# A change to a kernel

A Trainium2 kernel in Tile. Each change is traced through the code before it is run; then its result is given, and at the end why.

## The inputs

From the reference program:

~~~python
D_MODEL = 1024
BATCH = 1
SEQ = 1024
DEPTH = 1
ATT_HEADS = 16
ATT_KV_HEADS = 2
ATT_HEAD_DIM = 64
ATT_WIDTH = ATT_HEADS * ATT_HEAD_DIM
KV_WIDTH = ATT_KV_HEADS * ATT_HEAD_DIM
WINDOW = 128
ATT_BLOCK = 128
REL_BUCKETS = 32
REL_MAX_DIST = 128
SG_GROUPS = 8
SG_CHUNK = 128
SG_WIDTH = 1024
SG_GROUP_DIM = SG_WIDTH // SG_GROUPS
SSM_WIDTH = 2 * D_MODEL
SSM_HEAD_DIM = 64
SSM_HEADS = SSM_WIDTH // SSM_HEAD_DIM
SSM_GROUPS = 4
SSM_STATE = 128
SSM_CONV = 4
SSM_CHUNK = 128
SSM_CONV_DIM = SSM_WIDTH + 2 * SSM_GROUPS * SSM_STATE
N_BRANCHES = 3
IN_SIZES = (ATT_WIDTH, KV_WIDTH, KV_WIDTH, ATT_WIDTH,
            SG_WIDTH, SG_WIDTH, SG_WIDTH,
            SSM_WIDTH, SSM_CONV_DIM, SSM_HEADS,
            N_BRANCHES * D_MODEL)
IN_COLS = sum(IN_SIZES)
EPS = 1e-6
kernel_name = "hybrid_swa_sgu_ssd_gated_merge"
_first_inputs = setup_inputs
_narrow_inputs = setup_inputs
~~~

The reference program's inputs, by name, type and shape:

~~~text
x: float32 [1, 1024, 1024]
w_in: float32 [1, 1024, 13600]
norm_pre: float32 [1, 1024]
norm_post: float32 [1, 1024]
rel_bias: float32 [32, 16]
att_sinks: float32 [1, 16]
sg_ln_g: float32 [1, 1024]
sg_ln_b: float32 [1, 1024]
sg_w: float32 [1, 8, 128, 128]
sg_b: float32 [1, 8, 128]
ssm_conv_w: float32 [1, 4, 3072]
ssm_conv_b: float32 [1, 3072]
ssm_dt_bias: float32 [1, 32]
ssm_a_log: float32 [1, 32]
ssm_d: float32 [1, 32]
ssm_norm_g: float32 [1, 2048]
w_br_att: float32 [1, 1024, 1024]
w_br_sg: float32 [1, 1024, 1024]
w_br_ssm: float32 [1, 2048, 1024]
w_out: float32 [1, 1024, 1024]
~~~

## The kernel

This version passes the check below. Parts that the changes do not touch are left out, as marked.

~~~python
import math
from contextlib import ExitStack
import numpy as np
import concourse.bass as bass
import concourse.tile as tile
from concourse import mybir
from concourse.masks import make_identity
from concourse._compat import with_exitstack
F32 = mybir.dt.float32
F32R = mybir.dt.float32r
AF = mybir.ActivationFunctionType
ALU = mybir.AluOpType
AX = mybir.AxisListType
PSUM = bass.MemoryType.PSUM
DRAM = bass.MemoryType.DRAM
P = 128
S = 1024
D = 1024
NB = S // P
# ... lines 20 to 22 left out
NGATE = 2
NPY = 2
OFF = {}
_o = 0
for _n, _w in (("q", 1024), ("k", 128), ("v", 128), ("za", 1024), ("u", 1024), ("vs", 1024),
               ("zs", 1024), ("zm", 2048), ("x", 2048), ("B", 512), ("C", 512), ("dt", 32),
# ... lines 29 to 32 left out
def hybrid_kernel(ctx, tc, t, out):
    nc = tc.nc
    V, A, G, T = nc.vector, nc.scalar, nc.gpsimd, nc.tensor
    ctx.enter_context(tc.manual_schedule(engines={mybir.EngineType.PE}))
    const = ctx.enter_context(tc.tile_pool(name="const", bufs=1))
    dram = ctx.enter_context(tc.tile_pool(name="dram", bufs=1, space=DRAM))
# ... lines 39 to 45 stand in the diff
    make_identity(nc, ident)
    mhalf_row = const.tile([P, 64], F32, name="mhalf_row")
    mhalf = mhalf_row[:, 0:1]
    V.memset(mhalf, -0.5)
    V.memset(mhalf_row[:, 1:2], 1.0)
    one = mhalf_row[:, 1:2]
    dsk, ng, bcv = mhalf_row[:, 2:18], mhalf_row[:, 18:34], mhalf_row[:, 34:58]
    bst = const.tile([P, NB, 4, 8], F32, name="bst")
    ssum = const.tile([P, 32], F32, name="ssum")
    acs, etot, dth, edec = (const.tile([P, NB, 32], F32, name=nm) for nm in ("acs", "etot", "dth", "edec"))
    y_dr = dram.tile([32, P, S], F32, name="y_dr")
    gate_dr = dram.tile([24, P, S], F32, name="gate_dr")
    acs_dr = dram.tile([2 * P, P], F32, name="acs_dr")
    v_dr = dram.tile([P, NB, P], F32, name="v_dr")
    vs_dr = dram.tile([P, NB, D], F32, name="vs_dr")
# ... lines 61 to 66 stand in the diff
        V.tensor_scalar(dst, src, scale, EPS, op0=ALU.mult, op1=ALU.add)
        G.tensor_tensor(dst, dst, mhalf, op=ALU.pow)
    def load_w(src, pool=wp, bufs=3, eng=V):
        n = src.shape[-1]
        raw = pool.tile([P, n], F32, name="raw", tag="raw", bufs=bufs)
        nc.sync.dma_start(out=raw, in_=src)
        hi = pool.tile([P, n], F32R, name="whi", tag="whi", bufs=bufs)
        lo = pool.tile([P, n], F32R, name="wlo", tag="wlo", bufs=bufs)
        A.copy(hi, raw)
        eng.tensor_tensor(lo, raw, hi.bitcast(F32), op=ALU.subtract)
        return hi, lo
    def ct_unit(src, rhs, evac, cuts=(KT,)):
        def run(ws):
            whi, wlo = ws[0]
            acc = {}
            for k1, half in [(k1, half) for k1 in cuts for half in range(2)]:
                k0 = ([0] + list(cuts))[list(cuts).index(k1)]
                if k0 == 0:
                    acc[half] = psum(ps_mm, "mm")
                ps = acc[half]
                for kt in range(k0, k1):
                    ks = slice(kt * P, (kt + 1) * P)
                    T.matmul(ps, lhsT=whi[:, ks], rhs=rhs(0, kt, half), start=kt == 0, stop=False)
                    T.matmul(ps, lhsT=whi[:, ks], rhs=rhs(1, kt, half), start=False, stop=False)
                    T.matmul(ps, lhsT=wlo[:, ks], rhs=rhs(0, kt, half), start=False, stop=kt == KT - 1)
                if k1 == KT:
                    evac(half, ps)
                yield 5.2 * (k1 - k0) / KT
        return [src], run
    def tc_unit(srcs, lhs, evac, n, mid=None, lead=False):
        def run(ws):
            per = KT // len(ws)
            acc = {}
            plan = [(tt, 0, KT) for tt in range(NB)]
            if lead:
                plan = [(tt, 0, KT - 1) for tt in range(3)] + [(tt, KT - 1, KT) for tt in range(3)] + plan[3:]
            for tt, k0, k1 in plan:
                if k0 == 0:
                    acc[tt] = psum(ps_mm, "mm")
                o = acc[tt][:, :n]
                for kt in range(k0, k1):
                    if mid is not None and kt == KT // 2:
                        mid(tt)
                    whi, wlo = ws[kt // per]
                    ks = slice((kt % per) * n, (kt % per) * n + n)
                    T.matmul(o, lhsT=lhs(0, kt, tt), rhs=whi[:, ks], start=kt == 0, stop=False)
                    T.matmul(o, lhsT=lhs(1, kt, tt), rhs=whi[:, ks], start=False, stop=False)
                    T.matmul(o, lhsT=lhs(0, kt, tt), rhs=wlo[:, ks], start=False, stop=kt == KT - 1)
                if k1 == KT:
                    evac(tt, o)
                yield 2.6 * (k1 - k0) / KT
        return srcs, run
    class Stream:
        def __init__(self):
            self.units, self.loaded, self.cur, self.debt = [], None, None, 0.0
        def add(self, *units):
            self.units.extend(units)
        def _load(self):
            srcs, run = self.units.pop(0)
            return run([load_w(s) for s in srcs])
        def _step(self):
            while True:
                if self.cur is None:
                    if self.loaded is None:
                        if not self.units:
                            return None
                        self.loaded = self._load()
                    self.cur, self.loaded = self.loaded, None
                if self.loaded is None and self.units:
                    self.loaded = self._load()
                c = next(self.cur, None)
                if c is not None:
                    return c
                self.cur = None
        def fill(self, us):
            self.debt += us
            while self.debt > 1.3:
                c = self._step()
                if c is None:
# ... lines 146 to 148 left out
        def drain(self):
            while self._step() is not None:
                pass
            self.debt = 0.0
    st = Stream()
    class PairStream:
# ... lines 155 to 198 stand in the diff
                return None
# ... lines 200 to 212 stand in the diff
                T.matmul(o, lhsT=hi[:, ks], rhs=h0, start=kt == 0, stop=False)
# ... lines 214 to 220 stand in the diff
                if x is o:
                    eng.tensor_tensor(d, d, o, op=op)
                else:
                    eng.tensor_tensor(d, x, d, op=op)
                self.units[u][1](b, t[name])
            if i == 0:
                A.copy(tmp("s1"), o)
            elif i == 1:
                t["u2"] = self.pool.tile([P, 512], F32, name="tu", bufs=1)
                V.tensor_tensor(t["u2"], t["s1"][:, 4:], o, op=ALU.add)
            elif i == 2:
                A.copy(tmp("s5"), o)
                G.tensor_tensor(tmp("u4"), t["u2"], t["s5"][:, 4:], op=ALU.add)
            elif i == 3:
                V.tensor_tensor(tmp("u3"), t["u2"], o, op=ALU.add)
                block(22, G, "s5", t["u3"][:, 4:])
            elif i == 4:
                block(12, V, "u4", o)
            elif i == 5:
# ... lines 240 to 247 stand in the diff
                self._step()
    ph1 = ExitStack()
    edge = ph1.enter_context(tc.tile_pool(name="edge", bufs=1, side="right"))
    wcv = edge.tile([P, 120], F32, name="wcv")[:, 0:96].rearrange("p (t k) -> p t k", k=4)
    hp = ph1.enter_context(tc.tile_pool(name="hp", bufs=1, side="right"))
    hB = {(i, j): [hp.tile([P, 4, 512], F32R, name=f"h{i}{j}{part}") for part in range(2)]
# ... lines 254 to 258 left out
    vsp = tc.tile_pool(name="vsp", bufs=1)
    vsp_open = ExitStack()
    vsp = vsp_open.enter_context(vsp)
    def gate_unit(i):
        def evac(half, ps):
            for f in range(2):
                gt = vsp.tile([P, 256], F32, name="vst", bufs=3)
                A.activation(gt, ps[:, f * 256:(f + 1) * 256], AF.Tanh, scale=0.5)
                c0 = half * 512 + f * 256
                nc.sync.dma_start(out=gate_dr[i, :, c0:c0 + 256], in_=gt)
        return ct_unit(t["w_gate"][i], h_ct, evac)
    def vs_unit(qd):
        def evac(tt, o):
            vt = vsp.tile([P, 256], F32, name="vst", bufs=3)
            A.copy(vt, o)
            V.bn_stats(bst[:, tt, qd, 0:6], o)
            nc.sync.dma_start(out=vs_dr[:, tt, qd * 256:(qd + 1) * 256], in_=vt)
        return tc_unit([t["w_vs"][qd - 1][i] for i in range(2)], h_tc, evac, 256)
    def silu2(dst, ps):
        A.activation(dst, ps, AF.Tanh, scale=0.5)
        V.scalar_tensor_tensor(dst, dst, 1.0, ps, op0=ALU.add, op1=ALU.mult)
    if True:
        with tc.tile_pool(name="xp", bufs=1) as xp:
            gpre = xp.tile([P, D], F32, name="gpre")
            dtr = xp.tile([P, NB, 32], F32, name="dtr")
            dtb = xp.tile([P, 32], F32, name="dtb")
            alog = xp.tile([P, 32], F32, name="alog")
            def load_x(tt):
                xt = xp.tile([P, D], F32, name="xt", bufs=2)
                for i in range(1 if tt else 2):
                    f = slice(i * 512, (i + 1) * 512) if tt == 0 else slice(0, D)
                    nc.sync.dma_start(out=xt[:, f], in_=t["x"][tt * P:(tt + 1) * P, f])
                return xt
            def norm(tt, xt):
                sq = xp.tile([P, D], mybir.dt.bfloat16, name="sq", bufs=1)
                ss = xp.tile([P, 2], F32, name="ss", bufs=2)
# ... lines 295 to 305 left out
            def flip(tt, hh):
                for i in range(2):
# ... lines 308 to 311 left out
                    src = ps.rearrange("p (k s) -> p k s", k=4)
# ... lines 313 to 343 left out
            _, run = tc_unit(None, h_tc, first_evac, 416, mid=first_pre)
# ... lines 345 to 405 left out
    with ExitStack() as es:
        ac = es.enter_context(tc.tile_pool(name="ac", bufs=1, reuse_waits="tile"))
# ... lines 408 to 419 left out
        def q_unit(pr):
            def evac(half, ps):
                if half == 0:
                    qs[pr] = [ac.tile([P, S], F32R, name=f"q{i}", bufs=2) for i in range(2)]
                fs = slice(half * 512, (half + 1) * 512)
                for i in range(2):
                    r = slice(i * 64, (i + 1) * 64)
                    o = slice(64 - i * 64, 128 - i * 64)
                    q = qs[pr][i]
                    A.activation(q[r, fs], ps[r], AF.Copy, scale=0.125)
                    V.scalar_tensor_tensor(q[o, fs], ps[r], 0.125, q[r, fs].bitcast(F32),
                                           op0=ALU.mult, op1=ALU.subtract)
            return ct_unit(t["w_q"][pr], h_ct, evac)
        def za_unit(pr):
            def evac(half, ps):
                if half == 0:
                    za[pr] = ac.tile([P, S], F32, name="za", bufs=2)
                silu2(za[pr][:, half * 512:(half + 1) * 512], ps)
# ... lines 438 to 441 left out
        bias = ac.tile([P, 16, P], F32, name="bias")
# ... lines 443 to 447 left out
        G.affine_select(own, own, pattern=[[0, 2], [-1, P]], compare_op=ALU.is_ge, fill=0.0, base=0,
                        channel_multiplier=1)
# ... lines 450 to 512 left out
        def att_values(n):
# ... lines 514 to 516 left out
            po = psum(ps_ac, "ac")
            for bb in range(2):
                b = b0 + bb
                o = po[:, bb * 256:(bb + 1) * 256]
                ops = [(b, parts[0][0]), (b, parts[1][0])]
# ... lines 522 to 526 left out
            lo = ac.tile([64, 512], F32, name="lo", bufs=1)
# ... lines 528 to 538 left out
        for n in range(32 + 3):
            if n < 32:
                att_scores(n)
                if n % 4 == 0:
                    if n // 4 + 1 < 8:
                        st.add(q_unit(n // 4 + 1), za_unit(n // 4 + 1))
                    else:
                        st.add(*[vs_unit(qd) for qd in range(2, 4)], *[gate_unit(i) for i in range(NGATE)])
# ... lines 547 to 554 left out
    es7 = ExitStack()
    sop = es7.enter_context(tc.tile_pool(name="sop", bufs=1, side="right", reuse_waits="tile"))
    s2, s1, s4 = ([sop.tile([P, 4, 512], F32R, name=f"S{i}{part}") for part in range(2)] for i in (2, 1, 4))
    blocks = [hB[0, 0], s2, s1, hB[1, 0], s4, hB[1, 1], hB[0, 1]]
    def split(to, kt, src):
        hi, lo = (x[:, kt, :] for x in to)
        A.copy(hi, src)
        V.tensor_tensor(lo, src, hi.bitcast(F32), op=ALU.subtract)
    with tc.tile_pool(name="bp", bufs=1, reuse_waits="tile") as bp:
        made = []
        for kt in range(5):
            if kt < 4:
# ... lines 567 to 572 left out
                G.tensor_tensor(x1, r[1, 0], r[1, 1], op=ALU.add)
                G.tensor_tensor(x2, x1, r[0, 0], op=ALU.subtract)
                G.tensor_tensor(x3, r[0, 0], r[1, 0], op=ALU.subtract)
                G.tensor_tensor(x4, r[0, 1], x2, op=ALU.subtract)
                made.append((x1, x2, x3, x4))
            st.fill(10.4)
            if kt > 0:
                x1, x2, _, x4 = made[kt - 1]
                for to, x in ((s1, x1), (s2, x2), (s4, x4)):
                    split(to, kt - 1, x)
        st.drain()
        for kt in range(4):
            split(hB[1, 0], kt, made[kt][2])
    vsp_open.close()
# ... lines 587 to 592 stand in the diff
            d = d[:, 4:]
            A.activation(d, d, AF.Tanh, scale=0.5)
            i, half = NGATE + 2 * n + b % 10 - 1, b // 10 - 1
            nc.sync.dma_start(out=gate_dr[i, :, half * 512:(half + 1) * 512], in_=d)
        return [t["w_gp"][n][k] for k in range(2)], evac
    def chunks(dr, g, half, j):
        return dr[g, half * 4:(half + 1) * 4, :, j, :].rearrange("c p l -> p c l")
# ... lines 600 to 623 stand in the diff
                store(bc_dr, g, half, k, body)
        def evac(b, d):
            half, k = b // 10 - 1, b % 10 - 1
            if half == 1:
                held[k] = d
                return
# ... lines 630 to 780 stand in the diff
        nc.sync.dma_start(out=rs_dr, in_=rt)
    with ExitStack() as es:
        gp = es.enter_context(tc.tile_pool(name="gp", bufs=1, reuse_waits="tile"))
        lng = gp.tile([P, 8], F32, name="lng")
        lnb = gp.tile([P, 8], F32, name="lnb")
        mv = gp.tile([P, NB, 2], F32, name="mv")
        rsv = gp.tile([P, NB], F32, name="rsv")
        ones = gp.tile([P, P], F32, name="ones")
        V.memset(ones, 1.0)
        nc.sync.dma_start(out=lng, in_=t["ln_g"])
        nc.sync.dma_start(out=lnb, in_=t["ln_b"])
        for c in range(NB):
# ... lines 793 to 812 stand in the diff
            nc.sync.dma_start(out=vg, in_=vs_dr[:, :, gs])
            w = gp.tile([P, P], F32, name="sgw", bufs=2)
            nc.sync.dma_start(out=w, in_=t["sg_wT"][:, g, :])
            bb = gp.tile([P, P], F32, name="sgb", bufs=2)
            bcast_load(bb, t["sg_b"][gs])
# ... lines 818 to 826 stand in the diff
            for half in range(2):
                pm = psum(ps_ac, "ac")
                for j in range(4):
                    T.matmul(pm[:, j * P:(j + 1) * P], lhsT=vg[:, half * 4 + j, :], rhs=w, start=True, stop=True)
                yt = gp.tile([P, 4, P], F32, name="yts", bufs=2)
# ... lines 832 to 852 stand in the diff
    def slot(n):
        if n in spare:
            return spare.pop(n)
        k = n % 12
        return [(py if k < NPY else pz).tile([P, S], F32R, name=f"y{i}", tag=f"y{i}_{k}") for i in range(2)]
    rsb = {}
    def load_y(n, eng=V):
        raw = (py if n % 4 < 2 else pz).tile([P, S], F32, name=f"yraw{n % 4 // 2}", bufs=2)
        nc.sync.dma_start(out=raw, in_=y_dr[n])
        if n < 16:
            if n % 4 == 0:
                rsb[0] = py.tile([P, S], F32, name="rsb", bufs=1)
                bcast_load(rsb[0], rs_dr[n // 4 * 8:n // 4 * 8 + 8, :].rearrange("c l -> (c l)"))
            G.tensor_tensor(raw, raw, rsb[0], op=ALU.mult)
        hi, lo = slot(n)
        A.copy(hi, raw)
        eng.tensor_tensor(lo, raw, hi.bitcast(F32), op=ALU.subtract)
        return hi, lo
    ys, pools, merged = {}, [], []
    def br_unit(un, dd):
        gi = (2, 2, 0, 1)[un]
        gt = {}
        def rhs(part, kt, half):
            return ys[un * 8 + kt][part][:, half * 512:(half + 1) * 512]
        def evac(half, ps):
            if half == 0:
                gt[0] = pools[0].tile([P, S], F32, name="gld", bufs=2)
                nc.sync.dma_start(out=gt[0], in_=gate_dr[gi * 8 + dd])
            fs = slice(half * 512, (half + 1) * 512)
            m = merged[dd][:, fs]
            if un == 0:
                V.scalar_tensor_tensor(m, gt[0][:, fs], 1.0, ps, op0=ALU.add, op1=ALU.mult)
            else:
                tm = pools[0].tile([P, 512], F32, name="tm", bufs=2)
                V.scalar_tensor_tensor(tm, gt[0][:, fs], 1.0, ps, op0=ALU.add, op1=ALU.mult)
                V.tensor_tensor(m, m, tm, op=ALU.add)
        return ct_unit(t["w_br"][un * 8 + dd], rhs, evac, (2, 4, 5, 6, 7, KT) if un == dd == 0 else (KT,))
# ... lines 890 to 893 left out
    st.loaded = st._load()
# ... lines 895 to 897 left out
    pz = ctx.enter_context(tc.tile_pool(name="pz", bufs=1, reuse_waits="tile"))
# ... lines 899 to 913 left out
    for kt in range(KT):
        hi, lo = slot(32 + kt)
        A.activation(hi, merged[kt], AF.Copy, scale=0.5)
        V.scalar_tensor_tensor(lo, merged[kt], 0.5, hi.bitcast(F32), op0=ALU.mult, op1=ALU.subtract)
# ... lines 918 to 923 left out
    def o_unit(qd):
        def evac(tt, o):
            cs = slice(qd * 256, (qd + 1) * 256)
            sq = pz.tile([P, 256], F32, name="sqo", bufs=1)
            A.activation(sq, o, AF.Square, accum_out=ssq[:, tt, qd:qd + 1])
            V.tensor_tensor(merged[tt][:, cs], o, gpost[:, cs], op=ALU.mult)
            if qd < 3:
                return
            xt = py.tile([P, D], F32, name="xt2", tag="yraw0", bufs=2)
            nc.sync.dma_start(out=xt, in_=t["x"][tt * P:(tt + 1) * P, :])
            rs = pz.tile([P, 1], F32, name="rso", bufs=2)
            V.tensor_reduce(rs, ssq[:, tt, :], axis=AX.X, op=ALU.add)
            rsqrt(rs, rs, 1.0 / D)
            for i in range(2 if tt == NB - 1 else 1):
                f = slice(i * 512, (i + 1) * 512) if tt == NB - 1 else slice(0, D)
                V.scalar_tensor_tensor(merged[tt][:, f], merged[tt][:, f], rs, xt[:, f],
                                       op0=ALU.mult, op1=ALU.add)
                nc.sync.dma_start(out=out[tt * P:(tt + 1) * P, f], in_=merged[tt][:, f])
# ... lines 942 to 948 left out
def _layout(inp):
# ... lines 950 to 972 left out
    zu = np.stack([cols(OFF["zs"], 1024).reshape(D, 8, P), cols(OFF["u"], 1024).reshape(D, 8, P)], 2)
# ... lines 974 to 1009 left out
~~~

## The check

Each version is built for the chip and then run in the instruction-level simulator with its race detector on. The run must end, and the outputs must be finite and agree with the reference within bounds. A version can fail by a data race, a semaphore race, a deadlock, NaN or inf, wrong values, a read of memory that it has not written, or a refusal by the build. The simulator fills memory that was never written with NaN and refuses most reads of bytes that still belong to an earlier tile. Tile gives a tile its slot at its first write; tiles of one tag take their slots in the order in which the code first writes them, while other ready work may be reordered; a deadlock over slots is found when the kernel is built.

## Change 1, to the kernel above

~~~diff
--- before.py
+++ after.py
@@ -39,7 +39,8 @@
     wp = ctx.enter_context(tc.tile_pool(name="wp", bufs=1))
     ps_mm = ctx.enter_context(tc.tile_pool(name="ps_mm", bufs=3, space=PSUM))
     ps_tr = ctx.enter_context(tc.tile_pool(name="ps_tr", bufs=2, space=PSUM))
-    ps_ac = ctx.enter_context(tc.tile_pool(name="ps_ac", bufs=3, space=PSUM))
+    ac_open = ExitStack()
+    ps_ac = ac_open.enter_context(tc.tile_pool(name="ps_ac", bufs=3, space=PSUM))
     def psum(pool, tag):
         return pool.tile([P, 512], F32, name="ps_" + tag, tag=tag)
     ident = const.tile([P, P], F32, name="ident")
@@ -61,6 +62,7 @@
     rs_dr = dram.tile([32, P], F32, name="rs_dr")
     x_dr, z_dr = (dram.tile([4, NB, P, 4, P], F32, name=nm) for nm in ("x_dr", "z_dr"))
     bc_dr = dram.tile([4, NB, P, 2, P], F32, name="bc_dr")
+    uz_dr = dram.tile([8, P, S], F32, name="uz_dr")
     def bcast_load(dst, src):
         nc.sync.dma_start(out=dst, in_=src.unsqueeze(0).broadcast_to([P, src.shape[-1]]))
     def rsqrt(dst, src, scale):
@@ -155,44 +157,67 @@
         AHEAD = 4
         def __init__(self, pool, lhs):
             self.pool, self.lhs = pool, lhs
-            self.units, self.raw, self.ops, self.slot = [], {}, {}, None
-            self.prepared = self.done = self.loaded = 0
-            self.jobs = []
+            self.units, self.raw, self.b, self.ops, self.slot = [], {}, {}, {}, None
+            self.prepared = self.done = 0
+            self.late = None
+            self.waiting, self.active, self.begun = [], [], []
         def add(self, *units):
             self.units.extend(units)
-        def _load(self, u):
-            raw = []
-            for k in range(2):
+        def _load(self, u, k):
+            if u < len(self.units) and (u, k) not in self.raw:
                 r = wp.tile([P, 1024], F32, name="raw", tag="raw", bufs=3)
                 nc.sync.dma_start(out=r, in_=self.units[u][0][k])
-                raw.append(r)
-            (r1, r2) = raw
-            self.raw[u] = {"B11": r1[:, 0:512], "B12": r1[:, 512:], "B21": r2[:, 0:512], "B22": r2[:, 512:]}
-        def _sum(self, b, out, x, y, op):
-            b[out] = self.pool.tile([P, 512], F32, name="ts", bufs=2)
+                self.raw[u, k] = r
+                b = self.b.setdefault(u, {})
+                b[f"B{k + 1}1"], b[f"B{k + 1}2"] = r[:, 0:512], r[:, 512:]
+        def _sum(self, u, out, x, y, op):
+            b = self.b.get(u, {})
+            if out in b or u >= len(self.units):
+                return
+            if out == "T1":
+                b[out] = b[x]
+            else:
+                b[out] = self.pool.tile([P, 512], F32, name="ts", bufs=2)
             G.tensor_tensor(b[out], b[x], b[y], op=op)
+        def _second(self):
+            if self.late is not None:
+                lo, src, hi = self.late
+                V.tensor_tensor(lo, src, hi.bitcast(F32), op=ALU.subtract)
+                self.late = None
         def _prepare(self, q):
             u, i = divmod(q, 7)
-            while self.loaded <= u:
-                self._load(self.loaded)
-                self.loaded += 1
-            b = self.raw[u]
-            if i == 1:
-                self._sum(b, "T3", "B22", "B12", ALU.subtract)
-                self._sum(b, "T2", "T3", "B11", ALU.add)
-                G.tensor_tensor(b["B12"], b["B12"], b["B11"], op=ALU.subtract)
-                b["T1"] = b["B12"]
+            self._second()
+            if i == 0:
+                for k in range(2):
+                    self._load(u, k)
+                self._sum(u, "T3", "B22", "B12", ALU.subtract)
+                self._sum(u, "T2", "T3", "B11", ALU.add)
+            elif i == 1:
+                self._sum(u, "T1", "B12", "B11", ALU.subtract)
+                self._load(u + 1, 0)
+            elif i == 3:
+                self._load(u + 1, 1)
             elif i == 4:
-                self._sum(b, "T4", "T2", "B21", ALU.subtract)
-            src = b[("B11", "T2", "T1", "T3", "B22", "T4", "B21")[i]]
+                self._sum(u, "T4", "T2", "B21", ALU.subtract)
+            elif i == 6:
+                self._sum(u + 1, "T3", "B22", "B12", ALU.subtract)
+            src = self.b[u][("B11", "T2", "T1", "T3", "B22", "T4", "B21")[i]]
             if q % 2 == 0:
                 self.slot = [wp.tile([P, 1024], F32R, name=n, tag=n, bufs=3) for n in ("whi", "wlo")]
             hi, lo = (x[:, q % 2 * 512:q % 2 * 512 + 512] for x in self.slot)
             A.copy(hi, src)
-            V.tensor_tensor(lo, src, hi.bitcast(F32), op=ALU.subtract)
+            self.late = lo, src, hi
             self.ops[q] = hi, lo
             if i == 6:
-                del self.raw[u]
+                del self.b[u]
+        def _work(self):
+            for _ in range(2 if len(self.waiting) > 3 else 1):
+                while self.waiting and len(self.active) < 2 and (len(self.begun) < 2 or self.begun[-2] not in self.active):
+                    self.active.append(self.waiting.pop(0))
+                    self.begun.append(self.active[-1])
+                for job in list(self.active):
+                    if next(job, None) is None:
+                        self.active.remove(job)
         def _step(self):
             n = 7 * len(self.units)
             if self.done >= n:
@@ -200,13 +225,15 @@
             while self.prepared < min(n, self.done + 1 + self.AHEAD):
                 self._prepare(self.prepared)
                 self.prepared += 1
+            if self.prepared == self.done + 1:
+                self._second()
             u, i = divmod(self.done, 7)
             hi, lo = self.ops.pop(self.done)
+            o = psum(ps_ax, "ax") if self.done % 4 == 3 else psum(ps_mm, "mm")
             self.done += 1
             if i == 0:
                 self.t = {}
             t = self.t
-            o = psum(ps_ac, "ac") if i in (2, 5) else psum(ps_mm, "mm")
             for kt in range(4):
                 ks = slice(kt * P, (kt + 1) * P)
                 h0, h1 = (self.lhs(i, part, kt) for part in range(2))
@@ -214,7 +241,7 @@
                 T.matmul(o, lhsT=hi[:, ks], rhs=h1, start=False, stop=False)
                 T.matmul(o, lhsT=lo[:, ks], rhs=h0, start=False, stop=kt == 3)
             def tmp(name):
-                t[name] = self.pool.tile([P, 516], F32, name="tp", bufs=7)
+                t[name] = self.pool.tile([P, 516], F32, name="tp", bufs=8)
                 return t[name][:, 4:]
             def block(b, eng, name, x, op=ALU.add):
                 d = t[name][:, 4:]
@@ -240,8 +267,7 @@
                 block(21, V, "u3", o, ALU.subtract)
             else:
                 block(11, V, "s1", o)
-            if self.jobs and i in (1, 3, 4, 6):
-                self.jobs.pop(0)()
+            self._work()
             return 2.8
         def run(self, n):
             for _ in range(n):
@@ -587,6 +613,9 @@
     ep = es7.enter_context(tc.tile_pool(name="ep", bufs=1, side="right", reuse_waits="tile"))
     ap_open = ExitStack()
     ap = ap_open.enter_context(tc.tile_pool(name="ap", bufs=1, side="right", reuse_waits="tile"))
+    ac_open.close()
+    ps_ac = ctx.enter_context(tc.tile_pool(name="ps_a2", bufs=2, space=PSUM))
+    ps_ax = ctx.enter_context(tc.tile_pool(name="ps_ax", bufs=1, space=PSUM))
     pst = PairStream(ep, lambda i, part, kt: blocks[i][part][:, kt, :])
     def gate_pair(n):
         def evac(b, d):
@@ -600,24 +629,49 @@
     def store(dr, g, half, j, d):
         nc.sync.dma_start(out=chunks(dr, g, half, j), in_=d.rearrange("p (c l) -> p c l", c=4))
     def z_pair(g, n):
-        def evac(b, d):
-            d = d[:, 4:]
-            th = ap.tile([P, 512], F32, name="acc", bufs=3)
+        def silu(b, d):
+            th = ap.tile([P, 512], F32, name="acc", bufs=2)
             A.activation(th, d, AF.Tanh, scale=0.5)
+            yield 1
             V.scalar_tensor_tensor(d, th, 1.0, d, op0=ALU.add, op1=ALU.mult)
             store(z_dr, g, b // 10 - 1, 2 * n + b % 10 - 1, d)
+        def evac(b, d):
+            pst.waiting.append(silu(b, d[:, 4:]))
         return [t["w_zm"][2 * g + n][k] for k in range(2)], evac
+    def zu_pair(g):
+        us = {}
+        def silu(half, d, u):
+            th = ap.tile([P, 512], F32, name="acc", bufs=2)
+            A.activation(th, d, AF.Tanh, scale=0.5)
+            yield 1
+            V.scalar_tensor_tensor(d, th, 1.0, d, op0=ALU.add, op1=ALU.mult)
+            yield 1
+            V.scalar_tensor_tensor(d, u, 0.5, d, op0=ALU.mult, op1=ALU.mult)
+            nc.sync.dma_start(out=uz_dr[g, :, half * 512:(half + 1) * 512], in_=d)
+        def evac(b, d):
+            half, d = b // 10 - 1, d[:, 4:]
+            if b in (12, 22):
+                us[half] = d
+            else:
+                pst.waiting.append(silu(half, d, us.pop(half)))
+        return [t["w_zu"][g][k] for k in range(2)], evac
     def conv_pair(g, n):
         held = {}
         def conv(half, k, d):
             ti = g * 4 + 2 * n + k if n < 2 else 16 + 4 * k + g
             body = d[:, 4:]
-            acc = ap.tile([P, 512], F32, name="acc", bufs=3)
+            acc = ap.tile([P, 512], F32, name="acc", bufs=2)
             A.activation(acc, body, AF.Identity, scale=wcv[:, ti, 3:4], bias=bcv[:, ti:ti + 1])
+            yield 1
             for tap in range(3):
                 V.scalar_tensor_tensor(acc, d[:, 1 + tap:513 + tap], wcv[:, ti, tap:tap + 1], acc,
                                        op0=ALU.mult, op1=ALU.add)
-            silu2(body, acc)
+                if tap == 1:
+                    yield 1
+            yield 1
+            A.activation(body, acc, AF.Tanh, scale=0.5)
+            yield 1
+            V.scalar_tensor_tensor(body, body, 1.0, acc, op0=ALU.add, op1=ALU.mult)
             if n < 2:
                 store(x_dr, g, half, 2 * n + k, body)
             else:
@@ -630,151 +684,156 @@
             V.memset(d[:, 1:4], 0.0)
             d1 = held.pop(k)
             V.tensor_copy(d1[:, 1:4], d[:, 513:516])
-            pst.jobs.append(lambda: conv(0, k, d))
-            pst.jobs.append(lambda: conv(1, k, d1))
+            pst.waiting += [conv(0, k, d), conv(1, k, d1)]
         return [t["w_xbc"][3 * g + n][k] for k in range(2)], evac
     def hb(x, c, g):
         return x[:, c, g * 8:(g + 1) * 8].unsqueeze(2).broadcast_to([P, 8, 64])
     v8 = lambda x: x.rearrange("p (h d) -> p h d", h=8)
     v4 = lambda x: x.rearrange("p (j l) -> p j l", j=4)
-    with tc.tile_pool(name="mp", bufs=1, reuse_waits="tile") as mp:
+    gates = iter(range((24 - NGATE) // 2))
+    zu = iter(range(8))
+    for g, kinds in enumerate(("xzxzxg", "xzxzxgg", "xzxzxgg", "xzxzxgg", "ggguuuuuuuug")):
+        cv, z = iter((2, 0, 1)), iter(range(2))
+        for kind in kinds:
+            pst.add(conv_pair(g, next(cv)) if kind == "x" else z_pair(g, next(z)) if kind == "z"
+                    else zu_pair(next(zu)) if kind == "u" else gate_pair(next(gates)))
+    with tc.tile_pool(name="mp", bufs=1, reuse_waits="tile") as mp, tc.manual_schedule(
+            engines={mybir.EngineType.DVE, mybir.EngineType.Activation, mybir.EngineType.Pool, mybir.EngineType.SP}):
         gmask = mp.tile([P, P], F32, name="gmask")
         V.memset(gmask, 0.25)
         G.affine_select(gmask, gmask, pattern=[[1, P]], compare_op=ALU.is_ge, fill=0.0, base=0,
                         channel_multiplier=-1)
         state = mp.tile([P, 512], F32, name="st")
-        class Mix:
-            def __init__(self, g):
-                self.g, self.x, self.m, self.ea = g, None, None, None
-            def load_x(self, c):
-                self.x = mp.tile([P, 4, P], F32, name="xch")
-                nc.sync.dma_start(out=self.x, in_=x_dr[self.g, c])
-                self.bc = mp.tile([P, 2, P], F32, name="bcch")
-                nc.sync.dma_start(out=self.bc, in_=bc_dr[self.g, c])
-            def load_z(self, c):
-                self.z = mp.tile([P, 4, P], F32, name="zch")
-                nc.sync.dma_start(out=self.z, in_=z_dr[self.g, c])
-            def load_a(self, c):
-                rows = acs_dr[c * 32 + self.g * 8:c * 32 + self.g * 8 + 8, :]
-                self.m = []
+        xs, bcs, zz, segs, eas = {}, {}, {}, {}, {}
+        def load_x(n):
+            xs[n] = mp.tile([P, 4, P], F32, name="xch")
+            nc.sync.dma_start(out=xs[n], in_=x_dr[n // 8, n % 8])
+            bcs[n] = mp.tile([P, 2, P], F32, name="bcch", bufs=2)
+            nc.sync.dma_start(out=bcs[n], in_=bc_dr[n // 8, n % 8])
+        def load_z(n):
+            zz[n] = mp.tile([P, 4, P], F32, name="zch")
+            nc.sync.dma_start(out=zz[n], in_=z_dr[n // 8, n % 8])
+        def load_a(n):
+            g, c = divmod(n, 8)
+            rows = acs_dr[c * 32 + g * 8:c * 32 + g * 8 + 8, :]
+            segs[n] = []
+            for i in range(2):
+                seg = mp.tile([P, 4, P], F32, name="seg", bufs=2)
+                src = rows[i * 4:(i + 1) * 4].rearrange("h l -> (h l)").unsqueeze(0).broadcast_to([P, 4 * P])
+                nc.sync.dma_start(out=seg.rearrange("p h l -> p (h l)"), in_=src)
+                segs[n].append(seg)
+            if c > 0:
+                eas[n] = mp.tile([P, 4, P], F32, name="ea")
                 for i in range(2):
-                    seg = mp.tile([P, 4, P], F32, name="seg", bufs=2)
-                    src = rows[i * 4:(i + 1) * 4].rearrange("h l -> (h l)").unsqueeze(0).broadcast_to([P, 4 * P])
-                    nc.sync.dma_start(out=seg.rearrange("p h l -> p (h l)"), in_=src)
-                    self.m.append(seg)
-                if c > 0:
-                    self.ea = mp.tile([P, 4, P], F32, name="ea")
-                    for i in range(2):
-                        src = rows.rearrange("(j i) l -> i j l", i=2)[i].unsqueeze(0).broadcast_to([64, 4, P])
-                        nc.sync.dma_start(out=self.ea[i * 64:(i + 1) * 64], in_=src)
-            def local(self, c):
-                g = self.g
-                bT, cT = self.bc[:, 0, :], self.bc[:, 1, :]
-                pg = psum(ps_tr, "tr")
-                T.matmul(pg[:, 0:P], lhsT=bT, rhs=cT, start=True, stop=True)
-                T.transpose(pg[:, P:2 * P], bT, ident)
-                px = psum(ps_tr, "tr")
+                    src = rows.rearrange("(j i) l -> i j l", i=2)[i].unsqueeze(0).broadcast_to([64, 4, P])
+                    nc.sync.dma_start(out=eas[n][i * 64:(i + 1) * 64], in_=src)
+        def chunk(n):
+            g, c = divmod(n, 8)
+            seg = segs[n]
+            def relu(i):
                 for j in range(4):
-                    T.transpose(px[:, j * P:(j + 1) * P], self.x[:, j, :], ident)
-                gt = mp.tile([P, P], F32, name="gtm")
-                V.tensor_tensor(gt, pg[:, 0:P], gmask, op=ALU.mult)
-                self.b = mp.tile([P, P], F32, name="btok")
-                V.tensor_copy(self.b, pg[:, P:2 * P])
-                self.xd = mp.tile([P, 512], F32, name="xdt")
-                V.tensor_tensor(v8(self.xd), v8(px), hb(dth, c, g), op=ALU.mult)
-                self.cT = mp.tile([P, P], F32, name="cT")
-                if c > 0:
-                    A.copy(self.cT, cT)
-                if c + 1 < NB:
-                    self.xe = mp.tile([P, 512], F32, name="xde")
-                    G.tensor_tensor(v8(self.xe), v8(self.xd), hb(edec, c, g), op=ALU.mult)
-                self.y = mp.tile([P, 4, P], F32, name="y", bufs=2)
+                    A.activation(seg[i][:, j, :], seg[i][:, j, :], AF.Relu, scale=-1.0,
+                                 bias=acs[:, c, g * 8 + i * 4 + j:g * 8 + i * 4 + j + 1])
+            def local(i):
+                V.tensor_tensor(seg[i], seg[i], gt.unsqueeze(1).broadcast_to([P, 4, P]), op=ALU.mult)
+            x, bc = xs.pop(n), bcs.pop(n)
+            bT, cT = bc[:, 0, :], bc[:, 1, :]
+            pg = psum(ps_tr, "tr")
+            T.matmul(pg[:, 0:P], lhsT=bT, rhs=cT, start=True, stop=True)
+            T.transpose(pg[:, P:2 * P], bT, ident)
+            px = psum(ps_tr, "tr")
+            for j in range(4):
+                T.transpose(px[:, j * P:(j + 1) * P], x[:, j, :], ident)
+            gt = mp.tile([P, P], F32, name="gtm")
+            V.tensor_tensor(gt, pg[:, 0:P], gmask, op=ALU.mult)
+            b = mp.tile([P, P], F32, name="btok")
+            V.tensor_copy(b, pg[:, P:2 * P])
+            xd = mp.tile([P, 512], F32, name="xdt")
+            V.tensor_tensor(v8(xd), v8(px), hb(dth, c, g), op=ALU.mult)
+            y = mp.tile([P, 4, P], F32, name="y", bufs=2)
+            for j in range(4):
+                A.activation(y[:, j, :], x[:, j, :], AF.Copy, scale=dsk[:, g * 4 + j:g * 4 + j + 1])
+            yield
+            if c + 1 < NB:
+                load_x(n + 1)
+                xe = mp.tile([P, 512], F32, name="xde")
+                G.tensor_tensor(v8(xe), v8(xd), hb(edec, c, g), op=ALU.mult)
+            relu(0)
+            yield
+            A.activation(seg[0], seg[0], AF.Exp, scale=-1.0)
+            relu(1)
+            yield
+            local(0)
+            A.activation(seg[1], seg[1], AF.Exp, scale=-1.0)
+            if c > 0:
+                A.activation(eas[n], eas[n], AF.Exp)
+            if g < 3:
+                yield
+            local(1)
+            if c > 0:
+                po = psum(ps_ac, "ac")
                 for j in range(4):
-                    A.activation(self.y[:, j, :], self.x[:, j, :], AF.Copy, scale=dsk[:, g * 4 + j:g * 4 + j + 1])
-                for i, seg in enumerate(self.m):
-                    for j in range(4):
-                        A.activation(seg[:, j, :], seg[:, j, :], AF.Relu, scale=-1.0,
-                                     bias=acs[:, c, g * 8 + i * 4 + j:g * 8 + i * 4 + j + 1])
-                    A.activation(seg, seg, AF.Exp, scale=-1.0)
-                    V.tensor_tensor(seg, seg, gt.unsqueeze(1).broadcast_to([P, 4, P]), op=ALU.mult)
-                if c > 0:
-                    A.activation(self.ea, self.ea, AF.Exp)
-            def scan(self, c):
-                g, y = self.g, self.y
-                if c > 0:
-                    po = psum(ps_ac, "ac")
-                    for j in range(4):
-                        js = slice(j * P, (j + 1) * P)
-                        T.matmul(po[:, js], lhsT=state[:, js], rhs=self.cT, start=True, stop=True)
-                if c + 1 < NB:
-                    pn = psum(ps_ac, "ac")
-                    T.matmul(pn, lhsT=self.b, rhs=self.xe, start=True, stop=True)
-                pd = psum(ps_ac, "ac")
-                for h in range(8):
-                    r = slice((h % 2) * 64, (h % 2) * 64 + 64)
-                    T.matmul(pd[r, (h // 2) * P:(h // 2 + 1) * P], lhsT=self.xd[:, h * 64:(h + 1) * 64],
-                             rhs=self.m[h // 4][:, h % 4, :], start=True, stop=True)
-                if c > 0:
-                    t1 = mp.tile([P, 4, P], F32, name="t1")
-                    V.scalar_tensor_tensor(t1, v4(po), 0.5, self.ea, op0=ALU.mult, op1=ALU.mult)
-                if c + 1 < NB:
-                    if c == 0:
-                        A.copy(state, pn)
-                    else:
-                        G.tensor_tensor(v8(state), v8(state), hb(etot, c, g), op=ALU.mult)
-                        V.tensor_tensor(state, state, pn, op=ALU.add)
-                V.tensor_tensor(y, y, v4(pd), op=ALU.add)
-                if c > 0:
-                    G.tensor_tensor(y, y, t1, op=ALU.add)
-                G.tensor_tensor(y, y, self.z, op=ALU.mult)
-                sq = mp.tile([P, 4, P], F32, name="t1")
-                A.activation(sq, y, AF.Square)
-                for j in range(4):
-                    A.activation(y[:, j, :], y[:, j, :], AF.Copy, scale=ng[:, g * 4 + j:g * 4 + j + 1])
-                G.tensor_tensor(sq[:, 0:2, :], sq[:, 0:2, :], sq[:, 2:4, :], op=ALU.add)
-                self.ss = mp.tile([P, P], F32, name="ssy")
-                G.tensor_tensor(self.ss, sq[:, 0, :], sq[:, 1, :], op=ALU.add)
-                nc.sync.dma_start(out=y_dr[g * 4:(g + 1) * 4, :, c * P:(c + 1) * P].rearrange("j p s -> p j s"), in_=y)
-            def sums(self, c):
-                pn = psum(ps_tr, "tr")
-                T.matmul(pn[:, 0:1], lhsT=self.ss, rhs=one, start=True, stop=True)
-                A.copy(ssum[:, self.g * 8 + c:self.g * 8 + c + 1], pn[:, 0:1])
-        gates = iter(range((24 - NGATE) // 2 - 1))
-        def group(g, order):
-            cv, z = iter((2, 0, 1)), iter(range(2))
-            for kind in order:
-                pst.add(conv_pair(g, next(cv)) if kind == "x" else z_pair(g, next(z)) if kind == "z"
-                        else gate_pair(next(gates)))
-        group(0, "xxzxz")
+                    js = slice(j * P, (j + 1) * P)
+                    T.matmul(po[:, js], lhsT=state[:, js], rhs=cT, start=True, stop=True)
+                t1 = mp.tile([P, 4, P], F32, name="t1")
+                V.scalar_tensor_tensor(t1, v4(po), 0.5, eas.pop(n), op0=ALU.mult, op1=ALU.mult)
+            if c + 1 < NB:
+                pn = psum(ps_ac, "ac")
+                T.matmul(pn, lhsT=b, rhs=xe, start=True, stop=True)
+                if c == 0:
+                    A.copy(state, pn)
+                else:
+                    G.tensor_tensor(v8(state), v8(state), hb(etot, c, g), op=ALU.mult)
+            yield
+            pd = psum(ps_ac, "ac")
+            for h in range(8):
+                r = slice((h % 2) * 64, (h % 2) * 64 + 64)
+                T.matmul(pd[r, (h // 2) * P:(h // 2 + 1) * P], lhsT=xd[:, h * 64:(h + 1) * 64],
+                         rhs=seg[h // 4][:, h % 4, :], start=True, stop=True)
+            if 0 < c < NB - 1:
+                V.tensor_tensor(state, state, pn, op=ALU.add)
+            V.tensor_tensor(y, y, v4(pd), op=ALU.add)
+            if c > 0:
+                G.tensor_tensor(y, y, t1, op=ALU.add)
+            if c + 1 < NB:
+                load_a(n + 1)
+            yield
+            G.tensor_tensor(y, y, zz.pop(n), op=ALU.mult)
+            yield
+            if c + 1 < NB:
+                load_z(n + 1)
+            sq = mp.tile([P, 4, P], F32, name="t1")
+            A.activation(sq, y, AF.Square)
+            yield
+            G.tensor_tensor(sq[:, 0:2, :], sq[:, 0:2, :], sq[:, 2:4, :], op=ALU.add)
+            G.tensor_tensor(sq[:, 0, :], sq[:, 0, :], sq[:, 1, :], op=ALU.add)
+            yield
+            pn = psum(ps_tr, "tr")
+            T.matmul(pn[:, 0:1], lhsT=sq[:, 0, :], rhs=one, start=True, stop=True)
+            A.copy(ssum[:, n:n + 1], pn[:, 0:1])
+            for j in range(4):
+                A.activation(y[:, j, :], y[:, j, :], AF.Copy, scale=ng[:, g * 4 + j:g * 4 + j + 1])
+            if g < 3:
+                yield
+            nc.sync.dma_start(out=y_dr[g * 4:(g + 1) * 4, :, c * P:(c + 1) * P].rearrange("j p s -> p j s"), in_=y)
+        begin = {}
         for g in range(4):
-            group(g + 1, "xzxzxgg" if g < 2 else "xzxzxg" if g == 2 else "ggggg")
-            if g == 0:
-                pst.run(33)
-            mix = Mix(g)
-            mix.load_x(0)
-            mix.load_a(0)
-            pst.run(2)
             for c in range(NB):
-                mix.load_z(c)
-                mix.local(c)
-                if c + 1 < NB:
-                    mix.load_x(c + 1)
-                pst.run(4)
-                if pst.done % 7 in (3, 6):
-                    pst.run(1)
-                if c > 0:
-                    mix.sums(c - 1)
-                mix.scan(c)
-                if c + 1 < NB:
-                    mix.load_a(c + 1)
-                    pst.run(1)
-            pst.run(2)
-            mix.sums(NB - 1)
-            while pst.done < 7 * len(pst.units) - (2 if g < 3 else 0):
-                pst.run(1)
+                begin[45 + 49 * g + (6 if g < 3 else 5) * c] = g * 8 + c
+        running = []
+        while running or begin:
+            if pst.done % 49 == 41 and pst.done // 49 < 4:
+                n = pst.done // 49 * 8
+                load_x(n)
+                load_z(n)
+                load_a(n)
+            if pst.done in begin:
+                running.append(chunk(begin.pop(pst.done)))
+            running = [job for job in running if next(job, running) is not running]
+            pst.run(1)
         V.tensor_scalar(ssum, ssum, 1.0 / 2048.0, EPS, op0=ALU.mult, op1=ALU.add)
         G.tensor_tensor(ssum, ssum, mhalf.broadcast_to([P, 32]), op=ALU.pow)
-        rt = mp.tile([32, P], F32, name="ssy")
+        rt = mp.tile([32, P], F32, name="gtm")
         ps = psum(ps_tr, "tr")
         T.transpose(ps[0:32, 0:P], ssum, ident)
         A.copy(rt, ps[0:32, 0:P])
@@ -793,20 +852,7 @@
             V.bn_aggr(mv[:, c, :], bst[:, c, :, 0:6])
         V.tensor_scalar(rsv, mv[:, :, 1], EPS, None, op0=ALU.add)
         G.tensor_tensor(rsv, rsv, mhalf.broadcast_to([P, NB]), op=ALU.pow)
-        zs, sg = {}, {}
-        def zu_unit(g):
-            us = {}
-            def evac(b, d):
-                half, d = b // 10 - 1, d[:, 4:]
-                if b in (12, 22):
-                    us[half] = d
-                    return
-                th = ap.tile([P, 512], F32, name="acc", bufs=3)
-                A.activation(th, d, AF.Tanh, scale=0.5)
-                V.scalar_tensor_tensor(d, th, 1.0, d, op0=ALU.add, op1=ALU.mult)
-                zs[g, half] = gp.tile([P, 512], F32, name="zs", bufs=4)
-                V.scalar_tensor_tensor(zs[g, half], us.pop(half), 0.5, d, op0=ALU.mult, op1=ALU.mult)
-            return [t["w_zu"][g][k] for k in range(2)], evac
+        sg = {}
         def sg_load(g):
             gs = slice(g * P, (g + 1) * P)
             vg = gp.tile([P, NB, P], F32, name="vg", bufs=2)
@@ -818,9 +864,11 @@
             G.affine_select(w, w, pattern=[[1, P]], compare_op=ALU.is_ge, fill=0.0, base=0, channel_multiplier=-1)
             G.tensor_tensor(vg, vg, mv[:, :, 0:1].broadcast_to([P, NB, P]), op=ALU.subtract)
             V.tensor_tensor(vg, vg, rsv.unsqueeze(2).broadcast_to([P, NB, P]), op=ALU.mult)
-            sg[g] = vg, w, bb
+            uz = gp.tile([P, S], F32, name="uz", bufs=2)
+            nc.sync.dma_start(out=uz, in_=uz_dr[g])
+            sg[g] = vg, w, bb, uz
         def sg_mix(g):
-            vg, w, bb = sg.pop(g)
+            vg, w, bb, uz = sg.pop(g)
             pw = psum(ps_tr, "tr")
             T.matmul(pw[:, 0:P], lhsT=ones, rhs=w, start=True, stop=True)
             V.scalar_tensor_tensor(bb, pw[:, 0:P], lnb[:, g:g + 1], bb, op0=ALU.mult, op1=ALU.add)
@@ -832,21 +880,15 @@
                 V.scalar_tensor_tensor(yt, pm.rearrange("p (j s) -> p j s", j=4), lng[:, g:g + 1],
                                        bb.unsqueeze(1).broadcast_to([P, 4, P]), op0=ALU.mult, op1=ALU.add)
                 ytf = yt.rearrange("p j s -> p (j s)")
-                V.tensor_tensor(ytf, ytf, zs.pop((g, half)), op=ALU.mult)
+                V.tensor_tensor(ytf, ytf, uz[:, half * 512:(half + 1) * 512], op=ALU.mult)
                 nc.sync.dma_start(out=y_dr[24 + g, :, half * 512:(half + 1) * 512], in_=ytf)
+        left = 7 * len(pst.units) - 4 - pst.done
+        sg_load(0)
         for g in range(8):
-            pst.add(zu_unit(g))
-        for g in range(9):
-            if g < 8:
-                sg_load(g)
-                pst.run(4)
-            else:
-                pst.add(gate_pair((24 - NGATE) // 2 - 1))
-                pst.run(3)
-            if g > 0:
-                sg_mix(g - 1)
-            if g < 8:
-                pst.run(3)
+            pst.run((left * (g + 1)) // 8 - (left * g) // 8)
+            if g < 7:
+                sg_load(g + 1)
+            sg_mix(g)
     ap_open.close()
     py = ctx.enter_context(tc.tile_pool(name="py", bufs=1, reuse_waits="tile"))
     spare = {}
~~~

### Trace

1. The diff, hunk by hunk.
 - Pools: `ps_ac` goes into its own `ac_open`. Later it closes, and `ps_a2` (2 banks) and `ps_ax` (1 bank) take its place. `uz_dr` is new.
 - `PairStream`: weights load one raw half at a time, sums move, the low half is deferred in `late`. `jobs` becomes generators in `waiting`/`active`, advanced by `_work`. Every fourth step uses `ps_ax`; `tp` goes from 7 to 8 slots.
 - Epilogues: `z_pair`, `zu_pair` and `conv_pair` become generators; `acc` drops from 3 to 2 slots.
 - Mixing: `Mix` becomes the generator `chunk(n)`, started by `begin` at fixed values of `pst.done`, under a manual schedule of DVE, Activation, Pool and SP.
 - Tail: `rt` uses `gtm`; `zu_unit` disappears; `sg_load` reads `uz_dr`.

2. PSUM. Before: 3 + 2 + 3 = 8 banks. After the close: 3 + 2 + 2 + 1 = 8. `psum(ps_ax, "ax")` looks up a name that is bound before `pst.run` is first called. In a middle chunk `po` is read by the `t1` line, then `pn` and `pd` are written; `pd` takes the slot of `po`, whose reader is already emitted. Two slots are enough.

3. Raw and sum tiles. Is a slot retaken while a deferred read is still to be emitted? `raw` has 3 slots: two halves of unit u, and half 0 of u+1 at i=1. Half 1 of u+1 at i=3 takes the slot of unit u's half 0. The last read there is of T1 at i=2; its deferred subtract is emitted by the `self._second()` that opens the i=3 call. For `ts`, T4 at i=4 takes T3's slot after T3's low half has been flushed by that same opening call, and T3 of u+1 at i=6 takes T2's, last read by the T4 sum. Both close on `self._second()` at the head of `_prepare`.

4. Step arithmetic. "xzxzxg" is 6 units, or 42 steps; each later group of seven is 49; the last is 12 units, or 84. Total 42 + 147 + 84 = 273. Gates number 1 + 2 + 2 + 2 + 4 = 11 = (24 − 2)/2. The last chunk begins at 45 + 147 + 35 = 227, so the loop can finish.

5. Do the DRAM stores of x precede the loads in emission? A load traced before its store has no earlier write to depend on; Tile then orders the store after the load. So the emission order must be counted. In a conv unit, b=22 comes at i=3 and is held; b=12 at i=4 queues two generators (k=1); b=21 at i=5 is held; b=11 at i=6 queues two more (k=0).

6. `conv` has four yields: after Identity, after tap 1, after the loop, after Tanh. The fifth `next` performs the last multiply and `store`. `_work` advances each active job once per step, or twice when more than three wait, and admits at most two jobs. The admission loop runs before the advancing loop, so a job admitted after a finish starts on the following pass.

7. Group 0, steps numbered from 0, with cv order (2, 0, 1).
 - Unit 0 (n=2): pairs queued at steps 4 and 6; they run in 4–8 and 9–13.
 - Unit 1 (z): four jobs at 10–13. At step 13 four wait, so two passes run; the z jobs end at 14 and 16.
 - Unit 2 (n=0): queued at 18 and 20; run in 18–22 and 23–27.
 - Unit 3 (z): queued at 24–27; end at 28 and 30.
 - Unit 4 (n=1) covers steps 28–34: queued at 32 and 34. The first pair runs at 32, 33, 34, 35, 36. At step 34 only two jobs wait, so there is no double pass. The second pair is admitted at step 37 and advances at 37, 38, 39, 40, 41. Its `store` is emitted in step 41.

8. The load. The main loop tests `if pst.done % 49 == 41 and pst.done // 49 < 4:` before `pst.run(1)`. At `pst.done` = 41 steps 0 to 40 have run, and `load_x(0)` emits `nc.sync.dma_start(out=xs[n], in_=x_dr[n // 8, n % 8])`, the whole of `x_dr[0, 0]`, j = 0 to 3. The second pair of unit 4 is `conv(0, 0, d)` and `conv(1, 0, d1)`, which store j = 2·1 + 0 = 2. For half 0, `chunks` covers c = 0 to 3, including `x_dr[0, 0, :, 2, :]`. That pair has had four of five advances: Tanh is emitted, the store is not.

9. Can something else have written that block first? `x_dr` is written only by `store(x_dr, g, half, 2 * n + k, body)`, and (g=0, j=2, half 0) occurs in that one job. Can a hidden early run of `pst` shift the count? `pst` is created just before these definitions, and the only `pst.run` before the main loop's exit is the one inside it. The count and the jobs advance together in any case.

10. With SP under manual schedule, load and later store keep emission order on that queue, so the store cannot come first. The Trainium skill's DMA page makes a completion semaphore the ordering a kernel author has between DMAs; here no wait could help, as the write follows. The load brings 128 × 128 unwritten floats into `xs[0][:, 2, :]`. They are read at `pst.done` = 45 by `T.transpose(px..., x[:, j, :], ident)` and by the `y` activation.

11. Later groups, as comparison. Group 1's last conv unit is unit 10, steps 70–76; pairs run 74–78 and 79–83, and the load is at 90. Groups 2 and 3 repeat this with an offset of 49. Only group 0, one unit shorter, lacks the slack: its load comes one step early.

12. Slot waits at those later loads. At 90, `load_z(8)` precedes the read of `zz[7]` at 93 in emission, so SP stalls on Pool. Chunk 7's inputs are loaded already. The T3 sum that needs the raw load of step 90 is emitted on Pool in the step at 93, after the z multiply. No cycle appears in the printed lines.

13. Weighing. The early load is certain on every schedule, because program order itself puts the read before the only write. The block is never-written DRAM, filled with NaN, which would go on into `y`. The cause, and what is met first, is the read of unwritten memory; NaN further on is the alternative label. Forecast: the run fails on reading `x_dr[0, 0, :, 2, :]`.

Verdict before the run: it reads memory that it has not written, or goes out of bounds (chance of passing: 5 in 100).

### Result

The version produced NaN or inf.

~~~text
NonfiniteError: x_dr_94 has 16384 nan elements, 25%
~~~

## Trying a fix

Steps 7 to 10 found it: the 16384 NaN are j=2, 128·128 of the 65536 floats in `x_dr[0, 0]`, loaded at 41 and stored in step 41. The load must follow. `uz_dr` slips alike: `sg_load(6)` and `sg_load(7)`, at 260 and 264, precede stores in steps 260 and 266–267.

~~~diff
--- before.py
+++ after.py
@@ -693,5 +693,5 @@
     gates = iter(range((24 - NGATE) // 2))
     zu = iter(range(8))
-    for g, kinds in enumerate(("xzxzxg", "xzxzxgg", "xzxzxgg", "xzxzxgg", "ggguuuuuuuug")):
+    for g, kinds in enumerate(("xzxzxg", "xzxzxgg", "xzxzxgg", "xzxzxgg", "gguuuuuuuugg")):
         cv, z = iter((2, 0, 1)), iter(range(2))
         for kind in kinds:
@@ -823,5 +823,5 @@
         running = []
         while running or begin:
-            if pst.done % 49 == 41 and pst.done // 49 < 4:
+            if pst.done % 49 == 42 and pst.done // 49 < 4:
                 n = pst.done // 49 * 8
                 load_x(n)
~~~

Loads at 42, 91, 140 and 189 follow their stores and precede the chunks at 45, 94, 143 and 192. Chunk loops still exit at 236, leaving 33 steps. With each `u` one unit earlier, the last stores of `uz_dr[6]` and `uz_dr[7]` fall in steps 253 and 260, before loads at 260 and 264. Unit and gate counts, and the final gate, stay. The new order under manual scheduling, or a fault in left-out lines, remains the risk. Chance of passing: 77 in 100.

The patched version passed the check.

The run bears out that the `x_dr` load came one step early; it tests both hunks together, so neither is proven alone, nor the count for `uz_dr`, and the patched version was not run on a chip. The patch cures the fault. It gives up one of the four steps between load and chunk, and one gate unit ahead of the `u` units. For `uz_dr`, `sg_load(g)` after the `pst.run` of round g would also do, at the cost of its prefetch.

## Why change 1 failed

The rule comes from the code plus the check's NaN fill: Tile orders a read only after writes traced before it. Before the change, group 0 ran as "xxzxz" with `pst.run(33)` ahead of `mix.load_x(0)`, and its last conv job came off `jobs` in step 31. A chip would be harmed: the load would take stale DRAM bytes.

The reordered kinds address a second fault that no message shows. The same rule holds for `uz_dr`; before the change `zs` passed the product on in SBUF tiles, with no trip through DRAM.

The trace in hindsight. The forecast named the right fault and block, but not the label: the verdict was a read of unwritten memory, and the check reported NaN or inf. Steps 6 to 8 decided it, and they hold. The result agrees with step 9, that nothing else wrote that block first. Step 13 errs in its label: it expects the NaN to be met further on, while the message reports it on `x_dr` itself. Missing is any trace of the `sg_load` reads against the stores into `uz_dr`, a second fault by the count, which the failing run does not show and the patched version's pass does not test alone.

To carry over. Where a change turns DRAM stores into generators advanced per step and starts the loads at fixed step counts, count, for every load in the groups and in the tail, the step of the last store that it reads: that store must be emitted before the load. By the count, group 0 missed this by one step and `uz_dr[7]` in the tail by four, so the tail needs its own count.
